# A change to a kernel

A Trainium2 kernel in raw Bass. Each change is traced through the code before it is run; then its result is given, and at the end why.

## The inputs

From the reference program:

~~~python
D_MODEL = 1024
BATCH = 1
SEQ = 256
DEPTH = 2
HEAD_DIM = 64
ROPE_DIM = HEAD_DIM // 4
ROPE_THETA = 500000.0
NORM_EPS = 1e-6
Q_BLOCK = 128
D_FF = 4 * D_MODEL
A_HEADS = 8
A_NOPE = HEAD_DIM - ROPE_DIM
A_KV_RANK = 256
IDX_HEADS = 8
IDX_DIM = 64
TOPK_MAX = 256
B_HEADS = 8
C_HEADS = 16
C_KV_GROUPS = 2
C_HPG = C_HEADS // C_KV_GROUPS
CMP_LEN = 32
CMP_STRIDE = 16
CMP_HIDDEN = 2 * HEAD_DIM
SEL_LEN = 64
SEL_N_MAX = 16
WINDOW = 512
N_BRANCH = 3
FORCE_SCORE = 1e4
AB_WIDTHS = (A_HEADS * HEAD_DIM, A_KV_RANK, ROPE_DIM, IDX_HEADS * IDX_DIM, IDX_DIM, IDX_HEADS,
             B_HEADS * HEAD_DIM, B_HEADS * HEAD_DIM, B_HEADS * HEAD_DIM, B_HEADS)
AB_IN = sum(AB_WIDTHS)
C_WIDTHS = (C_HEADS * HEAD_DIM,) + (C_KV_GROUPS * HEAD_DIM,) * 6 + (C_HEADS * N_BRANCH,)
C_IN = sum(C_WIDTHS)
MIX_WIDTH_AB = (A_HEADS + B_HEADS) * HEAD_DIM
MIX_WIDTH_C = C_HEADS * HEAD_DIM
N_EVEN = (DEPTH + 1) // 2
N_ODD = DEPTH // 2
DEPTH_2 = 1
N_MIXERS = 2
EXPAND = 2
EPS = 1e-6
def setup_inputs(seed=0):
    out = dict(first_inputs(seed))
    for name, value in second_inputs(seed + 1).items():
        if name != "x":
            out[name + "_2"] = value
    return out
def setup_inputs(seed=0):
    import zlib
    import numpy as np
    out = dict(_drawn_inputs(seed))
    spreads = {}
    factors = {'a_kv_norm': 8.0,
     'a_kidx_norm': 3.246,
     'c_b_gate': 4.165,
     'c_pe_k': 21.963,
     'c_pe_v': 8.0,
     'l0_norm_g_2': 3.899,
     'l0_q_norm_g_2': 8.0,
     'l0_k_norm_g_2': 8.0,
     'l0_lam_q1_2': 8.0,
     'l0_lam_k1_2': 8.0,
     'l0_lam_q2_2': 32.544,
     'l0_lam_k2_2': 26.04,
     'l0_head_norm_g_2': 23.799}
    for name, (base, spread) in spreads.items():
        noise = np.random.default_rng([zlib.crc32(name.encode()), seed]).standard_normal(out[name].shape)
        drawn = base * np.exp(spread * noise) if base else spread * noise
        out[name] = __import__('jax').numpy.asarray(drawn.astype(out[name].dtype))
    for name, factor in factors.items():
        out[name] = (out[name] * factor).astype(out[name].dtype)
    return out
~~~

## The kernel

This version passes the check below. Parts that the changes do not touch are left out, as marked.

~~~python
from contextlib import ExitStack
import numpy as np
import concourse.bass as bass
from concourse import mybir
F32 = mybir.dt.float32
F32R = mybir.dt.float32r
ALU = mybir.AluOpType
ACT = mybir.ActivationFunctionType
AX = mybir.AxisListType
P = 128
SEQ = 256
T = SEQ // P
D = 1024
KD = D // P
DFF = 4096
HD = 64
# ... lines 17 to 30 left out
CG = 2
HPG = C_HEADS // CG
# ... lines 33 to 47 left out
UW = 1024
RAW = 5
SPLIT = 4
# ... lines 51 to 61 left out
FT = DFF // P
U_C = U_M0 + 2 * FT
# ... lines 64 to 69 left out
U_L = U_M1 + 2 * FT
UPS = 20
U_P = U_L + UPS - 4
UNITS = U_L + UPS * STEPS
TPP, PASSES = 10, 3
assert UPS % RAW == UPS % SPLIT == 0 and 2 * TPP == UPS and TPP * PASSES == FT - 2
# ... lines 76 to 82 left out
def l_unit(s):
    return U_L if s == 0 else U_P + UPS * (s - 1)
# ... lines 85 to 108 left out
def constants():
# ... lines 110 to 128 left out
    for half in range(2):
        c[:, C_HALF + half] = q // HD == half
# ... lines 131 to 135 left out
        s[h, h], s[LOW + h, h] = 1.0, 1.0
    return s.reshape(P, -1)
class Chain:
    def __init__(self, eng, sem):
        self.eng, self.sem, self.n = eng, sem, 0
    def link(self, *instructions):
        for ins in instructions:
            ins.then_inc(self.sem, 1)
            self.n += 1
        self.eng.wait_ge(self.sem, self.n)
def at(n, i=None, per=0):
    return n if i is None else i * per + n
def cnt(step, per, n):
    i, before = step
    return at(before * per + n, i, per)
def program(nc, x, stream, consts_d, cols_d, rows_d, sel_d, out):
    with ExitStack() as ctx:
        def sb(name, shape, dt=F32):
            return ctx.enter_context(nc.sbuf_tensor(name, shape, dt))
        def sem(name):
            return ctx.enter_context(nc.semaphore(name))
        raw = sb("raw", [P, RAW, UW])
        wh = sb("wh", [P, SPLIT, UW], F32R)
        wl = sb("wl", [P, SPLIT, UW], F32R)
        h = sb("h", [P, T, D])
        xhl = sb("xhl", [P, 2 * KD, 2, SEQ], F32R)
        xh, xl = xhl[:, :, 0, :], xhl[:, :, 1, :]
        Y = sb("Y", [P, T, AB_IN])
        QK = sb("QK", [P, 21, SEQ])
        o_tok = sb("o_tok", [P, T, D])
        ka = sb("ka", [P, T, 8, HD])
        va = sb("va", [P, T, 512])
        cst = sb("cst", [P, C_ALL])
        col = sb("col", [P, COL_ALL])
        row = sb("row", [P, R_ALL])
        zero = sb("zero", [P, 512], F32R)
        ones = sb("ones", [P, P])
        mhalf = sb("mhalf", [P, 32])
        mone = sb("mone", [P, T])
        probs = sb("probs", [P, DEEP, 2 * KEYS])
        sm = probs[:, 0, :].rearrange("p (a k) -> p a k", a=2)
        pr = probs[:, 1, :].rearrange("p (a k) -> p a k", a=2)
        pt = sb("pt", [P, 2, KEYS])
        pt2 = sb("pt2", [P, 2, KEYS])
        selr = sb("selr", [P, B_HEADS, P], F32R)
        decay = sb("decay", [P, SEQ], F32R)
        picked = sb("picked", [P, KEYS])
        idr = sb("idr", [P, P], F32R)
        hr = sb("hr", [P, 2, SEQ])
        hq = sb("hq", [P, 2, SEQ])
        hh = sb("hh", [P, 2, SEQ], F32R)
        hl = sb("hl", [P, 2, SEQ], F32R)
        st = sb("st", [P, 160])
        mx = sb("mx", [P, 64, T])
        nb = sb("nb", [P, 64, T])
        su = sb("su", [P, 64, T])
        rs = sb("rs", [P, 64, T])
        cf = sb("cf", [P, 64, T])
        abias = sb("abias", [P, KEYS])
        work = sb("work", [P, KEYS])
        held = sb("held", [P, 1])
        eps = sb("eps", [P, 2])
        m8 = sb("m8", [P, T, 8])
        sml = sb("sml", [P, 640])
        acc = [ctx.enter_context(nc.psum_tensor(f"acc{i}", [P, 512], F32)) for i in range(4)]
        pair = [ctx.enter_context(nc.psum_tensor(f"pair{i}", [P, 512], F32)) for i in range(2)]
        ptp = ctx.enter_context(nc.psum_tensor("ptp", [P, 512], F32))
        misc = ctx.enter_context(nc.psum_tensor("misc", [P, 512], F32))
        x_in = sem("x_in0"), sem("x_in1")
        id_in, c_in, sel_in = sem("id_in"), sem("c_in"), sem("sel_in")
        landed = [sem(f"landed{i}") for i in range(RAW)]
        w_hi, w_lo, w_used = sem("w_hi"), sem("w_lo"), sem("w_used")
        pool_const = sem("pool_const")
        zero_set = sem("zero_set")
        h_done = sem("h_done")
        turned, hi_out, lo_out = sem("turned"), sem("hi_out"), sem("lo_out")
        sq_done, rstd_done = sem("sq_done"), sem("rstd_done")
        ev_act, ev_dve = sem("ev_act"), sem("ev_dve")
        half_summed = sem("half_summed")
        fin_squared, fin_summed = sem("fin_squared"), sem("fin_summed")
        z_turned, z_act, z_dve = sem("z_turned"), sem("z_act"), sem("z_dve")
        z_cross, z_summed, sqr_done = sem("z_cross"), sem("z_summed"), sem("sqr_done")
        hid_hi, hid_lo = sem("hid_hi"), sem("hid_lo")
        act_c, dve_c, pool_c = sem("act_c"), sem("dve_c"), sem("pool_c")
        roped = sem("roped")
        a_stat, a_rstd = sem("a_stat"), sem("a_rstd")
        c_turned, c_hi, c_lo = sem("c_turned"), sem("c_hi"), sem("c_lo")
        dve_prep, act_prep, pe_prep = sem("dve_prep"), sem("act_prep"), sem("pe_prep")
        q_hi, q_lo = sem("q_hi"), sem("q_lo")
        sel_set, decay_set, picked_set = sem("sel_set"), sem("decay_set"), sem("picked_set")
        k_act, k_dve = sem("k_act"), sem("k_dve")
        masks_set, k_roped, o_seeded = sem("masks_set"), sem("k_roped"), sem("o_seeded")
        s_scored, s_peaked, s_exped = sem("s_scored"), sem("s_peaked"), sem("s_exped")
        s_turned, s_copied, s_mixed = sem("s_turned"), sem("s_copied"), sem("s_mixed")
        s_coef, s_scaled, c_added = sem("s_coef"), sem("s_scaled"), sem("c_added")
        cmp_scored, parts_added = sem("cmp_scored"), sem("parts_added")
        q_roped, dve_mid = sem("q_roped"), sem("dve_mid")
        idx_scored, idx_relu, idx_sum = sem("idx_scored"), sem("idx_relu"), sem("idx_sum")
        idx_sums_done = sem("idx_sums_done")
        scored, masked, negated, exped = sem("scored"), sem("masked"), sem("negated"), sem("exped")
        p_turned, p_out = sem("p_turned"), (sem("p_out0"), sem("p_out1"))
        pv_done, o_out = sem("pv_done"), sem("o_out")
        cf_done = sem("cf_done")
        lam_done = sem("lam_done")
        l_squared, l_sums, l_rsqrt, l_normed = (sem(f"l_{n}") for n in ("squared", "sums", "rsqrt", "normed"))
        l_z_tanh, l_z_silu = sem("l_z_tanh"), sem("l_z_silu")
        l_o_turned, l_o_hi, l_o_lo = sem("l_o_turned"), sem("l_o_hi"), sem("l_o_lo")
        l_table, l_recip, l_coef, l_eps, l_weights = (
            sem(f"l_{n}") for n in ("table", "recip", "coef", "eps", "weights"))
        l_half = sem("l_half")
        l_w_turned, l_w_out, l_pv_done = sem("l_w_turned"), sem("l_w_out"), sem("l_pv_done")
        l_o_squared, l_o_eps, l_o_rsqrt, l_o_done = (
            sem(f"l_{n}") for n in ("o_squared", "o_eps", "o_rsqrt", "o_done"))
        stored = sem("stored")
        sel_stage = probs[:, :, :].rearrange("p a k -> p (a k)")[:, 0:B_HEADS * P]
        ident = cst[:, C_ID:C_ID + P]
        tri = cst[:, C_TRI:C_TRI + P]
        caus = cst[:, C_CAUS:C_CAUS + KEYS]
        dist = cst[:, C_DIST:C_DIST + KEYS]
        TK = ((0, 0, P), (1, P, SEQ))
        def rope_tab(c, heads):
            v = cst[:, c:c + T * HALF].rearrange("p (t d) -> p t d", t=T)
            return v.unsqueeze(2).broadcast_to([P, T, heads, HALF])
        def heads_of(ap, n):
            return ap.rearrange("p t (h d) -> p t h d", h=n)
        def ss(n):
            return st[:, 2 * n:2 * n + 2]
        def rr(n):
            return st[:, 64 + 2 * n:64 + 2 * n + 2]
        N_A0, N_M0, N_A1, N_M1, N_F, N_L = range(6)
        S_CKV, S_KI = 6, 7
        r2 = st[:, 128:130]
        floor_l = st[:, 130:132]
        fin2 = ka[:, :, :, :].rearrange("p t h d -> p (t h d)")
        def mm3(out_, ah, al, bh, bl, start, stop_):
            nc.tensor.matmul(out_, ah, bh, start=start, stop=False, skip_group_check=True)
            nc.tensor.matmul(out_, ah, bl, start=False, stop=False, skip_group_check=True)
            return nc.tensor.matmul(out_, al, bh, start=False, stop=stop_, skip_group_check=True)
        def pe_group(pe, g, u0, n, w, k0=0, block_b=None, free=None, after=None, ready=None, close=True, late=False):
            for uu in range(n):
                u = u0 + uu
                pe.wait_ge(w_lo if block_b is None else w_hi, u + 1)
                if ready is not None:
                    ready(uu)
                if uu == 0 and free is not None:
                    free()
                elif uu == 0 and g >= 2:
                    pe.wait_ge(ev_act, left(g - 1))
                    pe.wait_ge(ev_dve, left(g - 1))
                if block_b is not None:
                    pe.wait_ge(hi_out, 4 * block_b + uu + 1)
                    for part, (x, w_) in enumerate(((xh, wh), (xh, wl), (xl, wh))):
                        if part == 1:
                            pe.wait_ge(w_lo, u + 1)
                        if part == 2:
                            if late and uu == 1:
                                after(0)
                            pe.wait_ge(lo_out, 4 * block_b + uu + 1)
                        for kk in range(2):
                            k = k0 + 2 * uu + kk
                            for t in range(T):
                                last = nc.tensor.matmul(acc[2 * (g % 2) + t][:, 0:w], x[:, k, t * P:(t + 1) * P],
                                                        w_[:, u % SPLIT, kk * GW:kk * GW + w],
                                                        start=uu == 0 and kk == 0 and part == 0,
                                                        stop=close and uu == n - 1 and kk == 1 and part == 2,
                                                        skip_group_check=True)
                else:
                    for kk in range(2):
                        k = k0 + 2 * uu + kk
                        for t in range(T):
                            ts = slice(t * P, (t + 1) * P)
                            ws = slice(kk * GW, kk * GW + w)
                            last = mm3(acc[2 * (g % 2) + t][:, 0:w], xh[:, k, ts], xl[:, k, ts],
                                       wh[:, u % SPLIT, ws], wl[:, u % SPLIT, ws],
                                       uu == 0 and kk == 0, close and uu == n - 1 and kk == 1)
                last.then_inc(w_used, 1)
# ... lines 312 to 324 left out
        def pe_turn_z(pe, z, blocks, bank=None):
            bank = pair[z % 2] if bank is None else bank
            for c, tiles in enumerate(blocks):
# ... lines 328 to 331 left out
        def pe_scores(m, qi, ki, half, keys=None, moff=0):
            b = slice(64 * half, 64 * half + 64)
            for t, k0, nk in TK:
                last = nc.tensor.matmul(pair[m % 2][:, k0:k0 + nk], QK[b, qi, t * P:(t + 1) * P],
                                        QK[b, ki, 0:nk], start=True, stop=keys is None,
                                        skip_group_check=True)
                if keys is not None:
                    last = nc.tensor.matmul(pair[m % 2][:, k0:k0 + nk], keys[0], keys[1][:, 0:nk],
                                            start=False, stop=True, skip_group_check=True)
# ... lines 341 to 347 left out
        def pe_pv(dst, src, v, w):
            for t, k0, nk in TK:
                for s in range(nk // P):
                    a = k0 + s * P
                    last = nc.tensor.matmul(dst[:, t * w:(t + 1) * w], src[:, a:a + P], v(s),
                                            start=s == 0, stop=s == nk // P - 1, skip_group_check=True)
            return last
        def act_split(act, u, i=None):
            act.wait_ge(landed[u % RAW], at(16 * (u // RAW + 1), i, 16 * UPS // RAW))
            if u >= SPLIT:
                act.wait_ge(w_used, at(u - SPLIT + 1, i, UPS))
            nc.scalar.activation(wh[:, u % SPLIT, :], raw[:, u % RAW, :], ACT.Copy).then_inc(w_hi, 1)
        def dve_split(dve, u, i=None):
            dve.wait_ge(w_hi, at(u + 1, i, UPS))
            nc.vector.tensor_tensor(wl[:, u % SPLIT, :], raw[:, u % RAW, :],
                                    wh[:, u % SPLIT, :].bitcast(F32), ALU.subtract).then_inc(w_lo, 1)
# ... lines 364 to 401 left out
        def evac(eng, g, u_end, t, dst, scale, w, i=None, view=None):
            eng.wait_ge(w_used, at(u_end, i, UPS))
            src = acc[2 * (g % 2) + t][:, 0:w]
# ... lines 405 to 410 left out
        def rope(eng, chain, ap, heads, tmp, done=None):
# ... lines 412 to 416 left out
            chain.link(*[eng.tensor_tensor(tv[k], a, b, ALU.mult)
                         for k, (a, b) in enumerate(((x1, c), (x2, s), (x2, c), (x1, s)))])
# ... lines 419 to 446 left out
        def z_out(z, n, dst, scale=None, bank=None):
# ... lines 448 to 451 left out
            elif scale is None:
# ... lines 453 to 505 left out
        def length(s):
            return UPS - 4 if s == 0 else UPS
# ... lines 508 to 522 left out
        def c_keys(g, part):
            return (xh, xl)[part][:, KD + 2 * g:KD + 2 * g + 2, :]
        def own(g):
            return slice(64 * g, 64 * g + 64), slice(64 - 64 * g, 128 - 64 * g)
        def c_q_half(z, g, rows):
            return c_q(4 * z, 4)[rows, g::2, :]
        def c_q_bank(z):
            return (pair[Z_C % 2], pair[(Z_C + 1) % 2], acc[3], acc[3])[z]
        KC_AT, VC_AT = 320, 352
        def cmp_bank(half):
            return acc[2 + half][:, :].rearrange("p (t h a n) -> p t h a n", t=T, h=HPG, a=2)
        FLOOR = -1e20
        def ab_bank(st, a, t):
            t_, k0, n = TK[t]
            return (pair, acc)[a][st % 2][:, k0:k0 + n]
        def c_bank(st, t):
            return (pair, acc)[t][st % 2][:, 0:2 * (t + 1) * P]
        def c_pt(st, a):
            return (pt, pt2)[st % 2][:, a, :]
        def c_mix(st):
            return hr[:, st % 2, :].rearrange("p (a t d) -> p a t d", a=2, t=T)
        def c_stat(tile, st):
            return tile[:, 2 * st:2 * st + 2, :]
        WAKE = 11
        opening = (pair[0], pair[1], ptp, misc)
        @block.sync
        def _(sp):
            def load(r, u):
                nc.sync.dma_start(raw[:, r, :], stream[u]).then_inc(landed[r], 16)
            for half in range(2):
                for t in range(T):
                    hs = slice(half * 512, (half + 1) * 512)
                    nc.sync.dma_start(h[:, t, hs], x[t][:, hs]).then_inc(x_in[half], 16)
                load(half, half)
            for r in range(2, RAW):
                load(r, r)
            nc.sync.dma_start(cst[:, P:], consts_d[:, P:]).then_inc(c_in, 16)
            nc.sync.dma_start(sel_stage, sel_d).then_inc(sel_in, 16)
            nc.sync.dma_start(row[:, :], rows_d).then_inc(c_in, 16)
            with sp.Fori(0, UNITS // RAW - 1) as lap:
                for r in range(RAW):
                    sp.wait_ge(w_lo, lap * RAW + (r + 1))
                    load(r, lap * RAW + (r + RAW))
            for u in range(UNITS // RAW * RAW, UNITS):
                sp.wait_ge(w_lo, u - RAW + 1)
                load(u % RAW, u)
            for i, (half, t, c0, n) in enumerate(LAST_PIECES):
                sp.wait_ge(h_done, H_END - 3 + i)
                nc.sync.dma_start(out[t][:, c0:c0 + n], h[:, t, c0:c0 + n]).then_inc(stored, 16)
            sp.wait_ge(stored, 16 * len(LAST_PIECES))
        @block.tensor
        def _(pe):
            mm = nc.tensor.matmul
            def blocks(z0, blks, js, ready):
                for j in js:
                    ready(j)
                    z_free(pe, z0 + j)
                    pe_turn_z(pe, z0 + j, blks[2 * j:2 * j + 2])
            def keep_clock(bank, n):
                for _ in range(n):
                    mm(bank[:, :], zero[:, 0:P], zero[:, :], start=True, stop=True, skip_group_check=True)
            def output_and_turn(g, u0, b, h0, behind):
                pe_group(pe, g, u0, 4, GW, block_b=b, after=behind)
                def turn(uu):
                    if uu in (1, 2):
                        pe.wait_ge(h_done, h0 + 2)
                        pe_turn_block(pe, b + 1, h, (uu - 1,))
                pe_group(pe, g + 1, u0 + 4, 4, GW, after=turn)
            def turn_h(b, h0, cc):
                pe.wait_ge(h_done, h0 + 2 * (cc // 2) + 2)
                pe_turn_block(pe, b, h, (cc,))
            def mlp(f0, u0, b, h0, next_b, next_h0):
                def up(f, u, i=None, blocks_k=range(KD)):
                    if blocks_k[0] == 0:
                        pe.wait_ge(w_lo, at(u + 1, i, UPS))
                    if blocks_k[0] == 0 and f0 + f >= 2:
                        pe.wait_ge(z_summed, at(f0 + f - 1, i, TPP))
                    for k in blocks_k:
                        if f == 0 and k % 2 == 0:
                            pe.wait_ge(lo_out, 4 * b + k // 2 + 1)
                        ks = slice(k * P, (k + 1) * P)
                        bank = (ptp, misc)[f % 2]
                        nc.tensor.matmul(bank[:, :], wh[:, u % SPLIT, ks],
                                         xhl[:, KD + k, :, :].rearrange("p a s -> p (a s)"),
                                         start=k == 0, stop=False, skip_group_check=True)
                        last = nc.tensor.matmul(bank[:, 0:SEQ], wl[:, u % SPLIT, ks], xh[:, KD + k, :],
                                                start=False, stop=k == KD - 1, skip_group_check=True)
                    if blocks_k[-1] == KD - 1:
                        last.then_inc(w_used, 1)
                def down_part(f, u, half, tiles=range(T), opens=False):
                    ws = slice(half * 512, (half + 1) * 512)
                    for t in tiles:
                        ts = slice(t * P, (t + 1) * P)
                        last = mm3(acc[2 * half + t][:, :], hh[:, f % 2, ts], hl[:, f % 2, ts],
                                   wh[:, u % SPLIT, ws], wl[:, u % SPLIT, ws], opens, f == FT - 1)
                    return last
                def down_ready(f, u, i=None):
                    pe.wait_ge(w_lo, at(u + 1, i, UPS))
# ... lines 621 to 628 stand in the diff
                up(1, u0 + 1, blocks_k=range(4))
                for ks in (range(4, 6), range(6, KD)):
                    up(0, u0, blocks_k=ks)
                    up(1, u0 + 1, blocks_k=ks)
                for f in range(TPP):
                    up(f + 2, u0 + 2 + 2 * f)
                    down(f, u0 + 3 + 2 * f)
                with pe.Fori(0, PASSES - 1) as i:
                    for f in range(TPP, 2 * TPP):
                        up(f + 2, u0 + 2 + 2 * f, i)
                        down(f, u0 + 3 + 2 * f, i)
                u = u0 + 2 * FT - 2
                down_ready(FT - 2, u)
                down_part(FT - 2, u, 0)
                down_ready(FT - 1, u + 1)
                down_part(FT - 1, u + 1, 0).then_inc(half_summed, 1)
                down_part(FT - 2, u, 1).then_inc(w_used, 1)
                down_part(FT - 1, u + 1, 1, (0,))
                turn_h(next_b, next_h0, 0)
                down_part(FT - 1, u + 1, 1, (1,)).then_inc(w_used, 1)
                turn_h(next_b, next_h0, 1)
            def turn_rest(b, h0, uu):
                if uu < 2:
                    turn_h(b, h0, 2 + uu)
            pe.wait_ge(zero_set, 1)
            keep_clock(acc[3], WAKE)
            pe.wait_ge(id_in, 32)
            for cc in range(4):
                pe.wait_ge(x_in[cc // 2], 32)
                for c in range(2):
                    for t in range(T):
                        f = (2 * cc + c) * P
                        last = nc.tensor.transpose(opening[cc][:, c * SEQ + t * P:c * SEQ + (t + 1) * P],
                                                   h[:, t, f:f + P], ident)
                last.then_inc(turned, 1)
            def turn_latent():
                pe.wait_ge(ev_act, 1)
                pe.wait_ge(ev_dve, 1)
                for c in range(2):
                    for t in range(T):
                        f = ACKV + c * P
                        last = nc.tensor.transpose(ptp[:, c * SEQ + t * P:c * SEQ + (t + 1) * P],
                                                   Y[:, t, f:f + P], ident)
                last.then_inc(c_turned, 1)
            def forget_sums():
                pe.wait_ge(dve_prep, 2)
                pe.wait_ge(pool_const, 1)
                pe.wait_ge(c_in, 32)
                mm(misc[0:8, 256:384], lsg[:, 0, :], tri, start=True, stop=True, skip_group_check=True)
                mm(misc[0:8, 384:512], lsg[:, 0, :], ones[:, :], start=True, stop=False, skip_group_check=True)
                mm(misc[0:8, 384:512], lsg[:, 1, :], tri, start=False, stop=True,
                   skip_group_check=True).then_inc(pe_prep, 1)
            def ab_turn(z):
                bank, blks = AB_Z[z]
                pe_turn_z(pe, z, blks, bank)
            def idx_scores(y):
                for t, k0, nk in TK:
                    for a, bank in enumerate((pair[y % 2], (misc, ptp)[y % 2])):
                        rows = slice(a * HD, (a + 1) * HD)
                        last = mm(bank[:, k0:k0 + nk], QK[rows, B_QI + y, t * P:(t + 1) * P], QK[rows, B_KI, 0:nk],
                                  start=True, stop=True, skip_group_check=True)
                        if t == T - 1:
                            last.then_inc(idx_scored, 1)
            def turn_p(st, a):
                pe.wait_ge(s_exped, 2 * st + a + 1)
                pe.wait_ge(s_copied, 2 * st + a)
                pb = probs[:, st % DEEP, :]
                for k, c0 in enumerate((a * P, 2 * P + a * SEQ, 3 * P + a * SEQ)):
                    last = nc.tensor.transpose(ptp[:, k * P:(k + 1) * P], pb[:, c0:c0 + P], ident)
                last.then_inc(s_turned, 1)
            def mix(st, v):
                pe.wait_ge(s_copied, 2 * st + 2)
                if st >= 1:
                    pe.wait_ge(s_scaled, st)
                for a in range(2):
                    last = pe_pv(misc[:, a * P:(a + 1) * P], c_pt(st, a), v(a), HD)
                last.then_inc(s_mixed, 1)
            def ab_scores(st):
                if st >= 2:
                    pe.wait_ge(s_peaked, 2 * (st - 1))
                q, k = (B_QB + st, B_KB + st) if st < FOX else (B_QA + st - FOX, B_KA + st - FOX)
                if st < FOX:
                    for a in range(2):
                        for t in range(T):
                            mm(ab_bank(st, a, t), selr[:, 2 * st + a, :], decay[:, 0:(t + 1) * P], start=t == 0,
                               stop=False, skip_group_check=True)
                for t in range(T):
                    for a in range(2):
                        rows = slice(a * HD, (a + 1) * HD)
                        last = mm(ab_bank(st, a, t), QK[rows, q, t * P:(t + 1) * P], QK[rows, k, 0:(t + 1) * P],
                                  start=st >= FOX, stop=True, skip_group_check=True)
# ... lines 720 to 833 left out
            for k in range(4):
# ... lines 835 to 837 left out
                for j in range(8):
                    ws = slice(j * P, (j + 1) * P)
                    c0 = (kv * NJ + uu * 8 + j) * CG * N_CMP
                    cs = slice(c0, c0 + CG * N_CMP)
                    last = mm3(misc[0:CG * N_CMP, kv * P:(kv + 1) * P], xw_h[:, cs], xw_l[:, cs],
                               wh[:, u % SPLIT, ws], wl[:, u % SPLIT, ws],
                               uu == 0 and j == 0, uu == 1 and j == 7)
                last.then_inc(w_used, 1)
                if k >= 2:
                    query_blocks(k - 2)
            def compressed(uu):
# ... lines 849 to 855 left out
                if uu == 2:
                    pe.wait_ge(dve_prep, 9)
                    for g in range(CG):
                        gs = slice(g * N_CMP, (g + 1) * N_CMP)
                        k0 = KC_AT + NC * g
                        mm(misc[:, k0:k0 + N_CMP], col[:, W2K:W2K + 2 * HD], gk[:, gs],
                           start=True, stop=True, skip_group_check=True)
                    mm(misc[:, VC_AT:VC_AT + HD], gvr, col[:, W2V:W2V + HD],
                       start=True, stop=True, skip_group_check=True).then_inc(pe_prep, 1)
            pe_group(pe, G_C + 2, U_CK, 4, GW, after=compressed)
            def c_scores(n):
# ... lines 867 to 870 left out
                for t in range(T):
                    for part in range(2):
                        last = mm(banks[t], c_q(n)[:, 0, t * P:(t + 1) * P], c_keys(n % CG, part)[:, :, 0:(t + 1) * P],
                                  start=part == 0, stop=part == 1, skip_group_check=True)
# ... lines 875 to 877 left out
            def compressed_scores(heads):
                if heads[0] % HPG == 0:
                    mm(cmp_bank(heads[0] // HPG)[:, :, :, 0, :], idr[:, :],
                       unseen[:, :, :].unsqueeze(2).broadcast_to([P, T, HPG, NC]), start=True, stop=False,
                       skip_group_check=True)
                for n in heads:
                    for t in range(T):
                        last = mm(cmp_bank(n // HPG)[:, t, n % HPG, :, :], c_q(n)[:, 0, t * P:(t + 1) * P],
                                  kcs[:, n % CG, :, :], start=False, stop=True, skip_group_check=True)
                if heads[-1] % HPG == HPG - 1:
                    last.then_inc(cmp_scored, 1)
            def c_iter(it):
# ... lines 890 to 917 left out
                if it == 11:
                    pe.wait_ge(dve_prep, 11)
                    for k in range(4):
                        last = nc.tensor.transpose(acc[3][:, k * P:(k + 1) * P], pc[:, k * P:(k + 1) * P], ident)
                    last.then_inc(pe_prep, 1)
                if it in (12, 14):
                    half = (14 - it) // 2
                    if half == 1:
# ... lines 926 to 928 left out
                    for t in range(T):
                        k = 2 * t + half
                        for r in range(2):
                            rows, cs = slice(64 * r, 64 * r + 64), slice(SEQ * r, SEQ * r + SEQ)
                            mm(acc[2 + r][:, t * SEQ:(t + 1) * SEQ], pct[rows, k * P:(k + 1) * P], vcb[rows, cs],
                               start=True, stop=True, skip_group_check=True).then_inc(pe_prep, 1)
# ... lines 935 to 964 left out
            mlp(FT, U_M1, 5, H_M0, 6, H_C)
# ... lines 966 to 993 left out
            def l_turn_output(s, hd):
# ... lines 995 to 997 left out
                elif hd > 0:
# ... lines 999 to 1053 left out
            def project(s):
                for j in range(4):
                    def free(j=j):
# ... lines 1057 to 1059 left out
                        elif s == 1:
                            pe.wait_ge(ev_act, E0 + j + 3)
                            pe.wait_ge(ev_dve, E0 + j + 3)
                        elif s > 1:
# ... lines 1064 to 1066 left out
            def output(s):
                for half in range(2):
                    def free(half=half):
                        pe.wait_ge(ev_act, E0 + 4 * (s + 1) + half + 3)
                        pe.wait_ge(ev_dve, E0 + 4 * (s + 1) + half + 3)
                    pe_group(pe, half, l_unit(s + 1) + 16 + 2 * half, 2, GW, k0=o_block(s, 0), free=free,
                             ready=lambda uu: pe.wait_ge(l_o_lo, HPS * s + 2 * uu + 2), close=s + 1 < FAST,
                             after=lambda uu, half=half: behind(s + 1, 16 + 2 * half + uu))
            def last_output(hd, half):
                u = U_LAST + hd
                if half == 0:
                    pe.wait_ge(w_lo, u + 1)
                    pe.wait_ge(l_o_lo, HPS * FAST + hd + 1)
                k, ws = o_block(FAST, hd), slice(half * GW, (half + 1) * GW)
                for t in range(T):
                    ts = slice(t * P, (t + 1) * P)
                    last = mm3(acc[2 * half + t][:, :], xh[:, k, ts], xl[:, k, ts], wh[:, u % SPLIT, ws],
                               wl[:, u % SPLIT, ws], False, hd == HPS - 1)
                    if hd == HPS - 1:
                        last.then_inc(l_half, 1)
                if hd < HPS - 1 and half == 1:
                    last.then_inc(w_used, 1)
# ... lines 1089 to 1104 left out
        def _(act):
# ... lines 1106 to 1140 left out
            def mlp(f0, u0, n, next_b, next_gain):
                def cross(f, u_end, i=None):
                    act.wait_ge(w_used, at(u_end, i, UPS))
                    if f0 + f >= 2:
                        act.wait_ge(z_summed, at(f0 + f - 1, i, TPP))
                    s_.activation(probs[:, f % 2, 0:SEQ], (ptp, misc)[f % 2][:, SEQ:2 * SEQ],
                                  ACT.Copy).then_inc(z_cross, 1)
                def high(f, u_free, i=None):
                    act.wait_ge(sqr_done, at(f0 + f + 1, i, TPP))
                    act.wait_ge(w_used, at(u_free, i, UPS))
                    s_.activation(hh[:, f % 2, :], hq[:, f % 2, :], ACT.Copy).then_inc(hid_hi, 1)
# ... lines 1152 to 1157 left out
                with act.Fori(0, PASSES) as i:
                    for f in range(TPP):
# ... lines 1160 to 1164 left out
                u = u0 + 2 * FT - 2
                high(FT - 1, u)
# ... lines 1167 to 1182 left out
            def relu(y):
                if y >= 2:
                    act.wait_ge(idx_sum, y - 1)
                for a, bank in enumerate((pair[y % 2], (misc, ptp)[y % 2])):
# ... lines 1187 to 1287 left out
            def q_high(z, turn):
                act.wait_ge(z_turned, turn + 1)
                for g in range(CG):
                    rows, _ = own(g)
                    src = c_q_bank(z)[rows, :].rearrange("p (c s) -> p c s", c=2)
                    s_.activation(c_q_half(z, g, rows), src, ACT.Copy, scale=SCALE).then_inc(q_hi, 1)
# ... lines 1294 to 1306 left out
            act.wait_ge(w_used, U_CMP + 4)
            for g in range(CG):
                src = c_q_bank(0)[own(g)[0], :].rearrange("p (c s) -> p c s", c=2)
                for rows in own(g):
                    s_.activation(c_keys(g, 0)[rows, :, :], src, ACT.Copy).then_inc(q_hi, 1)
            for it in range(1, STEPS_C + DEEP):
# ... lines 1313 to 1327 left out
                if it == 13:
                    act.wait_ge(pe_prep, 9)
                    for r in range(2):
                        s_.activation(o_tok[:, :, 512 + SEQ * r:512 + SEQ * (r + 1)],
                                      acc[2 + r][:, :].rearrange("p (t d) -> p t d", t=T), ACT.Copy).then_inc(o_seeded, 1)
            act.sem_inc(z_act, 2)
            output_and_turn(U_CO, 5, G_MLP1)
            mlp(FT, U_M1, N_M1, 6, G_L0)
# ... lines 1336 to 1404 left out
            def turned_heads(s, u):
                for k, v in enumerate(z_turn_at(s)):
# ... lines 1407 to 1431 left out
            for s in range(1, STEPS):
                for u in range(UPS):
# ... lines 1434 to 1452 left out
        def _(pool):
# ... lines 1454 to 1472 left out
            g.tensor_tensor(wl[:, 1, :], raw[:, 1, :], wh[:, 1, :].bitcast(F32), ALU.subtract).then_inc(w_lo, 1)
# ... lines 1474 to 1538 left out
            def norm(s, j):
                heads = slice(8 * j, 8 * j + 8)
# ... lines 1541 to 1567 left out
        def _(dve):
# ... lines 1569 to 1576 left out
            def residual_group(g, u0, n, half, i=None, ahead=True, scale=None):
# ... lines 1578 to 1580 left out
                dve.wait_ge(w_used, at(u0 + n, i, UPS))
                for t in range(T):
                    hs = h[:, t, half * 512:(half + 1) * 512]
                    if scale is None:
                        v_.tensor_tensor(hs, acc[2 * (g % 2) + t][:, :], hs, ALU.add).then_inc(h_done, 1)
                    else:
                        v_.scalar_tensor_tensor(out=hs, in0=hs, scalar=scale[:, t:t + 1], in1=acc[2 * (g % 2) + t][:, :],
# ... lines 1588 to 1636 left out
            def mlp(f0, u0, next_b, next_gain):
                def up_sum(f, i=None):
                    dve.wait_ge(z_cross, at(f0 + f + 1, i, TPP))
                    if f0 + f >= 2:
                        dve.wait_ge(sqr_done, at(f0 + f - 1, i, TPP))
# ... lines 1642 to 1644 left out
                    dve.wait_ge(z_summed, at(f0 + f + 1, i, TPP))
                    if f0 + f >= 2:
                        dve.wait_ge(hid_lo, at(f0 + f - 1, i, TPP))
                    v_.scalar_tensor_tensor(out=hq[:, f % 2, :], in0=hr[:, f % 2, :], scalar=0.0, in1=hr[:, f % 2, :],
                                            op0=ALU.max, op1=ALU.mult).then_inc(sqr_done, 1)
                def low(f, i=None):
                    dve.wait_ge(hid_hi, at(f0 + f + 1, i, TPP))
                    v_.tensor_tensor(hl[:, f % 2, :], hq[:, f % 2, :], hh[:, f % 2, :].bitcast(F32),
# ... lines 1653 to 1658 left out
                with dve.Fori(0, PASSES) as i:
                    for f in range(TPP):
# ... lines 1661 to 1664 left out
                u = u0 + 2 * FT - 2
                low(FT - 1)
                split(u + LEAD)
                dve.wait_ge(rstd_done, 2 if f0 == 0 else 4)
                for half in range(2):
                    if half == 0:
                        dve.wait_ge(half_summed, 1 if f0 == 0 else 2)
                    else:
                        dve.wait_ge(w_used, u + 2)
                    for t in range(T):
                        hs = h[:, t, half * 512:(half + 1) * 512]
                        v_.scalar_tensor_tensor(out=hs, in0=acc[2 * half + t][:, :], scalar=r2[:, t:t + 1],
                                                in1=hs, op0=ALU.mult, op1=ALU.add).then_inc(h_done, 1)
                    dve_turn_block(dve, next_b, next_gain, (half,))
# ... lines 1679 to 1817 left out
            for k, (a, b) in enumerate(((R_Q1, R_K1), (R_Q2, R_K2))):
# ... lines 1819 to 1829 left out
            def q_low(z, turn, seen):
                dve.wait_ge(z_turned, turn + 1)
                for g in range(CG):
                    rows, other = own(g)
                    dve.wait_ge(q_hi, seen + g + 1)
                    src = c_q_bank(z)[rows, :].rearrange("p (c s) -> p c s", c=2)
                    v_.scalar_tensor_tensor(out=c_q_half(z, g, other), in0=src, scalar=SCALE,
                                            in1=c_q_half(z, g, rows).bitcast(F32), op0=ALU.mult,
# ... lines 1838 to 1854 left out
            for kv, bank in enumerate((ptp, misc)):
                for g in range(CG):
                    rows = slice(64 * g, 64 * g + 64)
                    blk = bank[rows, 0:SEQ]
                    for a in range(2):
# ... lines 1860 to 1865 left out
                        last = v_.tensor_tensor(dst, win, col[rows, pe_c:pe_c + NJ].unsqueeze(2)
# ... lines 1867 to 1880 left out
            dve.wait_ge(w_used, U_CMP + 4)
# ... lines 1882 to 1917 left out
            for g in range(CG):
# ... lines 1919 to 1921 left out
                for rows in own(g):
                    v_.tensor_tensor(c_keys(g, 1)[rows, :, :], src, c_keys(g, 0)[natural, :, :].bitcast(F32),
# ... lines 1924 to 1933 left out
            for it in range(STEPS_C + DEEP):
# ... lines 1935 to 1950 left out
                if it in (7, 9):
                    b = it // 9
                    dve.wait_ge(cmp_scored, b + 1)
                    parts = acc[2 + b][:, :].rearrange("p (t h a n) -> p t h n a", t=T, h=HPG, a=2)
# ... lines 1955 to 1968 left out
                if it == 11:
                    dve.wait_ge(pe_prep, 5)
                    v_.tensor_copy(pct[:, :], acc[3][:, :]).then_inc(dve_prep, 1)
                if it in (14, 15):
# ... lines 1973 to 1976 left out
                    v_.tensor_tensor(os, acc[2 + r][:, :].rearrange("p (t d) -> p t d", t=T), os,
# ... lines 1978 to 1981 left out
            mlp(FT, U_M1, 6, G_L0)
# ... lines 1983 to 2008 left out
            def l_combine(s, hd):
# ... lines 2010 to 2018 left out
                for t, k0, nk in TK:
                    ks = slice(k0, k0 + nk)
# ... lines 2021 to 2078 left out
            def turned_heads(s, u):
                for k, v in enumerate(z_turn_at(s)):
# ... lines 2081 to 2112 left out
            for s in range(1, STEPS):
                for u in range(UPS):
# ... lines 2115 to 2136 left out
            for half, t, c0, n in LAST_PIECES:
                dve.wait_ge(l_half, 2 * half + t + 1)
                a0 = c0 - half * 512
                v_.tensor_tensor(h[:, t, c0:c0 + n], acc[2 * half + t][:, a0:a0 + n], h[:, t, c0:c0 + n],
                                 ALU.add).then_inc(h_done, 1)
def unit_stream(ab_w_in, a_w_uk, a_w_uv, ab_w_out, mlp_w1, mlp_w2, c_w_in, ck1, cv1, c_w_out, l_in, l_out):
# ... lines 2143 to 2151 left out
    def mlp(w1, w2):
        up = w1.reshape(KD, P, FT, P).transpose(2, 1, 0, 3).reshape(FT, 1, P, UW)
        down = w2.reshape(FT, 1, P, UW)
        out = [up[0], up[1]]
        for f in range(FT - 2):
            out += [up[f + 2], down[f]]
        return out + [down[FT - 2], down[FT - 1]]
# ... lines 2159 to 2179 left out
def kernel(**inputs):
# ... lines 2181 to 2198 left out
    rows = np.concatenate([a["ab_b_forget"][0], a["a_kidx_norm"][0], a["c_b_gate"][0].reshape(CG, HPG, 3).transpose(2, 1, 0).reshape(-1), a["l0_lam_q1_2"],
                           a["l0_lam_k1_2"], a["l0_lam_q2_2"], a["l0_lam_k2_2"], a["final_norm"]])
    rows = np.ascontiguousarray(np.broadcast_to(rows[None, :], (P, rows.shape[0])))
    arrays = {"x": np.ascontiguousarray(a["x"].reshape(T, P, D)), "stream": stream, "consts": constants(),
              "cols": cols, "rows": rows, "sel": selectors()}
# ... lines 2204 to 2209 left out
~~~

## The check

Each version is built for the chip and then run in the instruction-level simulator with its race detector on. The run must end, and the outputs must be finite and agree with the reference within bounds. A version can fail by a data race, a semaphore race, a deadlock, NaN or inf, wrong values, a read of memory that it has not written, or a refusal by the build. The simulator fills memory that was never written with NaN and refuses most reads of bytes that still belong to an earlier tile. The race detector takes semaphore waits and drains, with what follows from them, as order. Queue order serves between TensorE's matmuls and transposes, except in the row-tile case below; on another engine it does not order a compute instruction's write after an earlier compute instruction's read, whatever the distance. It also counts as data races, when nothing orders them, two engines on one PSUM bank and 32-partition quadrant, reads included; two matmuls from different row tiles of one tiling mode into one bank and quadrant; and two Pool instructions in which different Q7 cores both read or both write the same 16 partitions, the cores being counted from each operand's start partition. A wait on an engine's compute instruction covers its earlier compute instructions. Most reads of SBUF or PSUM bytes last written under another tensor's name are refused, padding included.

## Change 1, to the kernel above

~~~diff
--- before.py
+++ after.py
@@ -621,8 +621,17 @@
                     pe.wait_ge(hid_lo, at(f0 + f + 1, i, TPP))
                 def down(f, u, i=None):
                     down_ready(f, u, i)
-                    down_part(f, u, 0, opens=f == 0)
-                    down_part(f, u, 1, opens=f == 0).then_inc(w_used, 1)
+                    for part, (x_, w_) in enumerate(((hh, wh), (hh, wl), (hl, wh))):
+                        for swap in range(2):
+                            for half in range(2):
+                                for r in range(2):
+                                    t = r ^ swap
+                                    rows = slice(64 * r, 64 * r + 64)
+                                    last = mm(acc[2 * half + t][:, :], x_[rows, f % 2, t * P:(t + 1) * P],
+                                              w_[rows, u % SPLIT, half * 512:(half + 1) * 512],
+                                              start=f == 0 and part == 0 and swap == 0, stop=False,
+                                              skip_group_check=True)
+                    last.then_inc(w_used, 1)
                 up(0, u0, blocks_k=range(4))
                 turn_h(b, h0, 2)
                 turn_h(b, h0, 3)
~~~

### Trace

1. The diff has one hunk, in the body of `down` inside the tensor block's `mlp`.
   - Removed: two `down_part` calls, one per half. Each ran `mm3` on full 128-row operands into `acc[2*half+t]`.
   - Added: a nest over part (3), swap (2), half (2) and r (2), which makes 24 matmuls.
   - Each added matmul contracts 64 rows, `rows = slice(64 * r, 64 * r + 64)`, of `hh`/`hl` slot `f % 2` and of `wh`/`wl` slot `u % SPLIT`.
   - The target is `acc[2 * half + t]` with `t = r ^ swap`. One `then_inc(w_used, 1)` sits on the last matmul.
   - No semaphore, buffer or allocation is added. `down_part` stays in use for the tail.

2. Names and shapes. `mm = nc.tensor.matmul` is set at the top of the tensor block, so the closure finds it. The stationary slice is `x_[rows, f % 2, t*P:(t+1)*P]`, 64 partitions by 128 columns. The moving slice is `w_[rows, u % SPLIT, half*512:(half+1)*512]`, 64 by 512. Both operands start at the same partition, 0 or 64, which are legal row-tile positions. The output is 128 partitions by 512 fp32, exactly one 2 KiB bank. `hh`, `hl`, `wh` and `wl` are all F32R, so the dtypes match those of the removed calls. Nothing here gives the build a reason to refuse.

3. Are the operands written before they are read? `down_ready(f, u, i)` is kept. It waits on `w_lo` for the unit, and the context lines show `pe.wait_ge(hid_lo, at(f0 + f + 1, i, TPP))`. `hid_lo` follows `hid_hi` through the vector engine's `low`, and `w_lo` follows `w_hi`. All four operands are therefore complete. The row slices read only subsets of the same bytes.

4. Is the sum still right? Take half 0, t = 0, f = 0, part 0.
   - swap 0, r = 0 adds rows 0-63 of `hh·wh` into acc0 with `start=True`.
   - swap 1, r = 1 gives t = 0 and adds rows 64-127 without start.
   - Parts 1 and 2 add `hh·wl` and `hl·wh` in the same way.

   These are the three products of `mm3`, with K split in two. For t = 1 the starting matmul is the r = 1 one, and swap 1 with r = 0 adds the rest. Each of the four banks gets exactly one `start` at f = 0, before any other write of that pass. A start covers all four quadrants and 512 columns, so no later start clears the bits.

5. Stop flag and counts. `down` is called for f = 0..9 and, in the loop of two trips, for 10..19 and 20..29. It never sees f = FT-1 = 31, so the constant `stop=False` matches the old value. `last` after the nest is the part 2, swap 1, half 1, r = 1 matmul. It increments `w_used` once, as the old second `down_part` did, so the counts for `act_split` and the tail agree.

6. The nest run by hand for part 0, numbering the matmuls as (row tile, bank):
   - #0: tile 0, acc0
   - #1: tile 64, acc1
   - #2: tile 0, acc2
   - #3: tile 64, acc3
   - #4: tile 0, acc1 (swap 1, r = 0, t = 1)
   - #5: tile 64, acc0 (r = 1, t = 0)
   - #6: tile 0, acc3
   - #7: tile 64, acc2

   Each adjacent pair (r = 0, r = 1) targets different banks, which is clearly the intent of `r ^ swap`. Yet every bank receives writes from both row tiles: acc0 by #0 and #5, acc1 by #1 and #4, acc2 by #2 and #7, acc3 by #3 and #6.

7. What orders #1 (tile 64, acc1) before #4 (tile 0, acc1)? The nest contains no `wait_ge` between them; the only waits are in `down_ready` before #0. Both matmuls use tiles of 64 rows by 128 columns, hence one tiling mode. Both write 128 output partitions, so all four quadrants of acc1 are shared. The Trainium skill's PSUM page quotes the vendor that different row tiles cannot access the same PSUM bank at the same time and that software must synchronise them. It also records collision error 1004 when two row tiles of one tiling mode write one bank and quadrant.

8. Could queue order close this? The Trainium skill's TensorE page says matmuls start and complete in program order, but also that matmuls on different row tiles run concurrently with starts a few nanoseconds apart. Completion order alone does not keep the two write streams apart. A distance of three instructions is no wait, and the check states that queue order serves between TensorE instructions except across row tiles. The pair #1/#4 is therefore unordered in the detector's sense, and so is #0/#5.

9. A middle trip and the joints between parts. Part 0's #5 (tile 64, acc0) is followed by part 1's #0 (tile 0, acc0) two matmuls after #6, again with no wait between. In a middle trip (f = 15) the full-array `up` stands between successive `down` calls, but a conflict already lies inside a single `down`, so `up` does not help. It recurs for every f from 0 to 29.

10. Contrast with the printed row-tile users. `idx_scores` sends a = 0 to `pair[y % 2]` and a = 1 to `(misc, ptp)[y % 2]`. `ab_bank` picks `(pair, acc)[a]`. The iterations 12 and 14 write `acc[2 + r]` with rows from r. In each of these one bank belongs to one row tile within the group. The added nest alone gives one bank to two tiles.

11. Other accesses to these banks. The vector engine reads acc0 and acc1 after `half_summed`, and acc2 and acc3 after `w_used` at `u + 2`. Both increments are on later TensorE instructions in the tail, so cross-engine order is unchanged. What precedes `down` on these banks is also as it was: the first write to acc0..acc3 still follows the first `down_ready`.

12. Weighing. The arithmetic, flags, counts and operand readiness hold, so wrong values, deadlock and NaN have no printed cause. The certain fault is in the first `down` of the first mlp: #1 and #4 (and #0 and #5) write one PSUM bank and quadrant from different row tiles of one mode, with nothing but queue order between them. The forecast is that the race detector reports a PSUM data race there. The remaining doubt is whether the detector treats the three-matmul spacing as order.

Verdict before the run: it fails with a data race (chance of passing: 10 in 100).

### Result

The version failed with a data race.

~~~text
PsumBankConflict: PSUM bank conflict (core 0): PE WRITE(acc1) and the earlier PE WRITE(acc1) both use PSUM bank 1, partitions 0-31, and nothing orders them: the earlier instruction is PE instruction #726 and engine PE is only synchronized with PE instructions through #708. PSUM collision: two Tensor Engine matmuls from different row tiles (stationary operands at SBUF partitions 64 and 0, tiling mode 64x128) write the same PSUM bank quadrant (partitions 0-127 and 0-127) without ordering. The PE array runs different row tiles of one tiling mode concurrently; on trn2 this is NRT error 1004 (PSUM_COLLISION) at 4 or more fp32 columns per matmul and silently wrong sums at 1-2 columns.
Prior Instruction I-1049 :  PE Matmult out=[dt.float32@acc1_set:[[512, 128], [1, 512]]] in=[dt.float32r@wh_set+263168:[[4096, 64], [1, 512]], dt.float32r@hh_set+32896:[[512, 64], [1, 128]]] start_tensor_calc=True stop_tensor_calc=False tile_size=(64, 128) tile_position=(64, 0) 
Current Instruction I-1052 :  PE Matmult out=[dt.float32@acc1_set:[[512, 128], [1, 512]]] in=[dt.float32r@wh_set+1024:[[4096, 64], [1, 512]], dt.float32r@hh_set+128:[[512, 64], [1, 128]]] start_tensor_calc=False stop_tensor_calc=False tile_size=(64, 128) tile_position=(0, 0) 
~~~

## Trying a fix

Steps 6 and 7 found it: `acc1` is written by #1 from row tile 64 (I-1049) and #4 from row tile 0 (I-1052), with PE synchronized only through #708, before #726. A wait must separate swap directions; making direction outermost needs one per `down`, and alternating its order by `f` keeps neighbouring calls aligned.

~~~diff
--- before.py
+++ after.py
@@ -213,4 +213,5 @@
         ev_act, ev_dve = sem("ev_act"), sem("ev_dve")
         half_summed = sem("half_summed")
+        tiles_swapped = sem("tiles_swapped")
         fin_squared, fin_summed = sem("fin_squared"), sem("fin_summed")
         z_turned, z_act, z_dve = sem("z_turned"), sem("z_act"), sem("z_dve")
@@ -622,6 +623,9 @@
                 def down(f, u, i=None):
                     down_ready(f, u, i)
-                    for part, (x_, w_) in enumerate(((hh, wh), (hh, wl), (hl, wh))):
-                        for swap in range(2):
+                    for turn, swap in enumerate((f % 2, 1 - f % 2)):
+                        if turn == 1:
+                            last.then_inc(tiles_swapped, 1)
+                            pe.wait_ge(tiles_swapped, at(f0 // FT * TPP * PASSES + f + 1, i, TPP))
+                        for part, (x_, w_) in enumerate(((hh, wh), (hh, wl), (hl, wh))):
                             for half in range(2):
                                 for r in range(2):
~~~

Each direction's twelve matmuls keep one row tile per bank; the wait covers everything before the swap. `TPP` is even, so the alternation also meets correctly at each trip boundary. Counts run 1 to 30, then 31 to 60, matching `f0 // FT * TPP * PASSES`. Starts remain first at `f == 0`. The risks are a wrong loop count, or a collision at the joints with full-array matmuls or left-out lines; both look small. Chance of passing: 88 in 100.

The patched version passed the check.

The pass confirms that a completion wait between the swap directions orders the row tiles, and that the alternation by `f` and the counts 1 to 60 hold in the simulator; the patched version was not run on a chip. The patch cures the fault. It keeps the row-tile pairs and gives up the overlap across the one direction change in each `down`. No other printed place needs mending.

## Why change 1 failed

The deciding rule stands in the Trainium skill's PSUM page and in the check: different row tiles of one tiling mode may not write one bank and quadrant unordered, and queue order does not serve there. Before the change the full 128-row operands of `down_part` through `mm3` protected these banks.

A chip is exposed too: that page measured error 1004 at 4 or more fp32 columns, and these matmuls have 512.

The trace in hindsight. The forecast was right, and steps 6 and 7 decided it by listing row tile and bank for the eight matmuls of part 0. Recounted, these hold: 24 matmuls, one start per bank at f = 0, two loop trips covering f = 10 to 29, and one `w_used` increment per call. Step 3 leans partly on left-out lines, since the `hid_lo` increment in `low` is not printed. The result settles the doubt of step 12: a spacing of three matmuls is no order to the detector. The failing run stopped before it could test the sums of step 4; the patched version adds the same products in another order, and its outputs agreed with the reference within bounds.

To carry over. When a full-array matmul is split into row tiles, list (row tile, bank) over the whole nest, not only adjacent pairs: wherever one bank and quadrant pass from one row tile to another of the same tiling mode, a completion wait or a drain must order the two writes.
